# A change to a kernel

A Trainium2 kernel in Tile for eight cores. Each change is traced through the code before it is run; then its result is given, and at the end why.

## The inputs

From the reference program:

~~~python
D_MODEL = 2048
BATCH = 1
SEQ = 256
DEPTH = 1
CHUNK = 64
Q_BLOCK = 128
MIX_WIDTH = D_MODEL
ATTN_WIDTH = MIX_WIDTH // 2
RET_WIDTH = MIX_WIDTH - ATTN_WIDTH
ATTN_HEADS = 8
HEAD_DIM = ATTN_WIDTH // ATTN_HEADS
KV_HEADS = 2
KV_WIDTH = KV_HEADS * HEAD_DIM
IDX_HEADS = 16
IDX_DIM = 64
TOPK_MAX = 256
RET_HEADS = 8
RET_DK = RET_WIDTH // RET_HEADS
RET_DV = RET_WIDTH // RET_HEADS
ROT_BASE = 10000.0
N_GROUPS = 4
EXPERTS_PER_GROUP = 8
N_EXPERTS = N_GROUPS * EXPERTS_PER_GROUP
TOP_EXPERTS = 2
EXPERT_FF = D_MODEL // 4
EPS = 1e-6
IN_SPLITS = (ATTN_WIDTH, KV_WIDTH, KV_WIDTH,
             IDX_HEADS * IDX_DIM, IDX_DIM, IDX_HEADS,
             RET_WIDTH, RET_WIDTH, RET_WIDTH, RET_WIDTH)
IN_WIDTH = sum(IN_SPLITS)
kernel_name = "hybrid_dsa_retention_hmoe"
_drawn_inputs = setup_float32
def setup_float32(seed: int = 0) -> dict:
    key = jax.random.key(0)
    ks = jax.random.split(key, 16)
    f32 = jnp.float32
    def nrm(k, shape, fan_in):
        return jax.random.normal(k, shape, f32) * (fan_in ** -0.5)
    def gain(k, shape):
        return 1.0 + 0.01 * jax.random.normal(k, shape, f32)
    return {
        "x": jax.random.normal(ks[0], (BATCH, SEQ, D_MODEL), f32),
        "norm1_g": gain(ks[1], (DEPTH, D_MODEL)),
        "w_in": nrm(ks[2], (DEPTH, D_MODEL, IN_WIDTH), D_MODEL),
        "q_norm_g": gain(ks[3], (DEPTH, HEAD_DIM)),
        "k_norm_g": gain(ks[4], (DEPTH, HEAD_DIM)),
        "idx_k_ln_w": gain(ks[5], (DEPTH, IDX_DIM)),
        "idx_k_ln_b": 0.01 * jax.random.normal(ks[6], (DEPTH, IDX_DIM), f32),
        "ret_norm_g": gain(ks[7], (DEPTH, RET_WIDTH)),
        "w_out": nrm(ks[8], (DEPTH, MIX_WIDTH, D_MODEL), MIX_WIDTH),
        "norm2_g": gain(ks[9], (DEPTH, D_MODEL)),
        "w_group": nrm(ks[10], (DEPTH, D_MODEL, N_GROUPS), D_MODEL),
        "w_router": nrm(ks[11], (DEPTH, N_GROUPS, D_MODEL, EXPERTS_PER_GROUP), D_MODEL),
        "w1": nrm(ks[12], (DEPTH, N_EXPERTS, D_MODEL, EXPERT_FF), D_MODEL),
        "w3": nrm(ks[13], (DEPTH, N_EXPERTS, D_MODEL, EXPERT_FF), D_MODEL),
        "w2": nrm(ks[14], (DEPTH, N_EXPERTS, EXPERT_FF, D_MODEL), EXPERT_FF),
    }
def setup_float32(seed=0):
    import zlib
    import numpy as np
    out = dict(_drawn_inputs(seed))
    spreads = {}
    factors = {'q_norm_g': 5.297,
     'k_norm_g': 6.074,
     'idx_k_ln_b': 4.309,
     'ret_norm_g': 4.447,
     'norm2_g': 3.047}
    for name, (base, spread) in spreads.items():
        noise = np.random.default_rng([zlib.crc32(name.encode()), seed]).standard_normal(out[name].shape)
        drawn = base * np.exp(spread * noise) if base else spread * noise
        out[name] = __import__('jax').numpy.asarray(drawn.astype(out[name].dtype))
    for name, factor in factors.items():
        out[name] = (out[name] * factor).astype(out[name].dtype)
    return out
def setup_inputs():
    return {k: jnp.asarray(v).astype(jnp.bfloat16) for k, v in setup_float32(0).items()}
~~~

## The kernel

This version passes the check below. Parts that the changes do not touch are left out, as marked.

~~~python
import ml_dtypes
import numpy as np
import concourse.bass as bass
from concourse import mybir
from concourse.replica_groups import get_cc_xor_peer_info
F32 = mybir.dt.float32
BF16 = mybir.dt.bfloat16
A = mybir.AluOpType
AF = mybir.ActivationFunctionType
AX = mybir.AxisListType
BF16_NP = ml_dtypes.bfloat16
GROUPS = [list(range(8))]
EPS = 1e-6
NEG = -1.0e30
DEPTH = 4
CAP = 32
def input_shard_spec():
    return {}
def _tables():
    half = 64
    inv = (1.0 / (np.float32(10000.0) ** np.linspace(0.0, 1.0, half, dtype=np.float32))).astype(np.float32)
    ang = (np.arange(256, dtype=np.float32)[:, None] * inv[None, :]).astype(np.float32)
    c, s = np.cos(ang.astype(np.float64)), np.sin(ang.astype(np.float64))
    rot = np.stack([c, s]).reshape(2, 2, 128, 64).transpose(2, 0, 1, 3).reshape(128, 256).astype(np.float32)
    lg = np.log1p(-np.exp2(-5.0 - np.arange(8)))
    core = []
    for r in range(8):
        sel = np.zeros((128, 2, 32), np.float32)
        for q in range(32):
            t = 32 * r + q
            sel[t % 128, t // 128, q] = 1.0
        vis = np.where(np.arange(4) <= r // 2, 0.0, NEG)
        vis = np.broadcast_to(vis, (128, 4))
        n = np.arange(256).reshape(2, 128).T
        gq = np.exp(lg[r] * n)
        gk = np.exp(-lg[r] * n) * 128.0 ** -0.5
        core.append(np.concatenate([sel.reshape(128, 64), vis, gq, gk], 1).astype(np.float32))
    return rot, np.stack(core)
C_ID, C_ONE, C_CAU, C_G4, C_IO, C_F32, C_UP, C_SS, C_SH = 0, 128, 256, 384, 512, 544, 544, 672, 736
K_SEL, K_VIS, K_GQ, K_GK, K_N = 0, 64, 68, 70, 72
def kernel(tc, ins, outs):
    nc = tc.nc
    V, S, PE, G = nc.vector, nc.scalar, nc.tensor, nc.gpsimd
    rot_np, core_np = _tables()
    rot_d = nc.inline_tensor(rot_np, "tab_rot")
    core_d = nc.inline_tensor(core_np, "tab_core")
    pid = nc.partition_id()
    x_d = ins["x"][0]
    win = ins["w_in"][0]
    wout_d = ins["w_out"][0]
    with tc.sbuf_pool(name="sb", bufs=1) as sb, tc.psum_pool(name="pp", bufs=6) as pp, tc.psum_pool(name="pq", bufs=1) as pq:
        def T(name, shape, dt, off):
            return sb.tile(shape, dt, name=name, offset=off)
        def PS(shape, dt=F32, own=None):
            if own is None:
                full = pp.tile([128, 512], F32, name="bank", tag="bank")
            else:
                full = pq.tile([128, 512], F32, name=own, tag=own)
            n = int(np.prod(shape[1:]))
            if dt == F32:
                ap = full[0:shape[0], 0:n]
            else:
                ap = full[:].bitcast(dt)[0:shape[0], 0:n]
            if len(shape) == 3:
                ap = ap.rearrange("p (a b) -> p a b", a=shape[1])
            elif len(shape) == 4:
                ap = ap.rearrange("p (a b c) -> p a b c", a=shape[1], b=shape[2])
            return ap
        WB = 16384
        W0 = 65152
        wt = []
        for e in range(4):
            where = [W0 + (3 * e + i) * WB for i in range(3)] if e < 3 else [None, W0, None]
            wt.append([T(f"w{i}_{e}", [128, 16, 512] if i < 2 else [128, 4, 2048], BF16, where[i]) if where[i] is not None else None for i in range(3)])
        w2c = T("w2c", [128, 8, 4, 256], BF16, W0 + WB)
        split = [T("w0_3a", [128, 8, 512], BF16, 9216), T("w0_3b", [128, 8, 512], BF16, 30720)]
        def wcols(e, i, a, b):
            if e == 3 and i == 0:
                return split[a // 8][:, a % 8:a % 8 + b - a, :]
            return wt[e][i][:, a:b, :]
        E2 = W0 + 2 * 3 * WB
        xth = T("xth", [128, 16, 256], BF16, E2)
        xtl = T("xtl", [128, 16, 256], BF16, E2 + 8192)
        wr = T("wr", [128, 16, 512], BF16, E2 + 16384)
        o = E2 + 2 * WB
        qi = T("qi", [128, 8, 64], F32, o)
        tqs = T("tqs", [128, 256], F32, o + 2048)
        kT = T("kT", [128, 2, 256], F32, o + 3072)
        kTs = T("kTs", [128, 512], F32, o + 5120)
        ikn = T("ikn", [128, 2, 128], F32, o + 7168)
        ikT = T("ikT", [128, 256], F32, o + 8192)
        rd = T("rd", [128, 4, 256], F32, o + 9216)
        sc = T("sc", [128, 256], F32, o + 13312)
        mb = T("mb", [128, 256], F32, o + 14336)
        m8 = T("m8", [128, 8], F32, o + 15360)
        cstb = T("cstb", [128, C_SH], BF16, 0)
        cst = T("cst", [128, C_F32], F32, 1472)
        csn = T("csn", [128, 256], F32, 3648)
        cor = T("cor", [128, K_N], F32, 5696)
        vecT = T("vecT", [128, 32], F32, 5984)
        wrt = T("wrt", [128, 2, 36], F32, 6112)
        st = T("st", [128, 64], F32, 6400)
        st2 = T("st2", [128, 64], F32, 6656)
        g2b = T("g2b", [128, 256], F32, 6912)
        vrw2 = T("vrw2", [8, 128], BF16, 8896)
        vrow = T("vrow", [32, 128], BF16, 7936)
        wrb = T("wrb", [128, 4, 2, 8], BF16, 8192)
        wgb = T("wgb", [128, 2, 4], BF16, 8320)
        g2r = T("g2r", [1, 256], BF16, 8352)
        g2p = T("g2p", [128, 2], BF16, 9152)
# ... lines 111 to 131 left out
        with nc.allow_low_precision("bf16 hi/lo pairs and expert activations"):
            V.memset(warm[:], 0.0)
            V.memset(cstb[:], 1.0)
            ident = cst[:, C_ID:C_ID + 128]
            ones = cst[:, C_ONE:C_ONE + 128]
            identb = cstb[:, C_ID:C_ID + 128]
# ... lines 138 to 145 left out
            G.memset(ones, 1.0)
            G.tensor_copy(ident, identb)
            G.tensor_tensor(ssb, identb[:, 0:64], identb[:, 64:128], A.add)
            G.tensor_tensor(g4[:, 0:64], ident[:, 0:64], ident[:, 64:128], A.add)
            G.tensor_tensor(g4[:, 0:32], g4[:, 0:32], g4[:, 32:64], A.add)
            for i in range(1, 4):
# ... lines 152 to 158 left out
            def load_cols(w, start, n):
                nc.sync.dma_start(out=w[:], in_=win[:, bass.ds(start, n)].rearrange("(j p) f -> p j f", p=128))
            stream = []
            small = [
                (cor[:], core_d[bass.ds(pid, 1), :, :].rearrange("o p f -> p (o f)")),
                (vrw2[2:3, :].rearrange("p (r d) -> p r d", r=2), ins["idx_k_ln_w"][:, :].unsqueeze(1).broadcast_to([1, 2, 64])),
                (vrw2[3:4, :].rearrange("p (r d) -> p r d", r=2), ins["idx_k_ln_b"][:, :].unsqueeze(1).broadcast_to([1, 2, 64])),
                (vrw2[0:1, :], ins["q_norm_g"][:, :]),
                (vrw2[1:2, :], ins["k_norm_g"][:, :]),
                (vrw2[4:5, :], ins["ret_norm_g"][:, bass.ds(pid * 128, 128)]),
                (csn[:], rot_d[:, :]),
                (g2p[:], ins["norm2_g"][0, bass.ds(pid * 256, 256)].rearrange("(p a) -> p a", a=2)),
                (g2r[:], ins["norm2_g"][:, bass.ds(pid * 256, 256)]),
                (wgb[:], ins["w_group"][0, bass.ds(pid * 256, 256), :].rearrange("(p a) g -> p a g", a=2)),
                (wrb[:], ins["w_router"][0, :, bass.ds(pid * 256, 256), :].rearrange("g (p a) e -> p g a e", a=2)),
            ]
            def load_small():
                if small:
                    out, in_ = small.pop(0)
                    nc.sync.dma_start(out=out, in_=in_)
            def put(out, in_):
                d = nc.sync.dma_start(out=out, in_=in_)
                if len(stream) >= DEPTH:
                    tc.add_manual_dep(d.ins, stream[-DEPTH].ins.name, mybir.DependencyInfo(mybir.DependencyClass.Sync, mybir.DependencyReason.DATA))
                stream.append(d)
                load_small()
            load_cols(wk, pid * 74 + (pid // 7) * 1018 + 1024, 80)
            load_small()
            for c in range(2):
                nc.sync.dma_start(out=wqi[:, 8 * c:8 * c + 8, :], in_=win[1024 * c:1024 * c + 1024, bass.ds((pid % 4) * 256 + (pid // 4) * 1536, 256)].rearrange("(j p) f -> p j f", p=128))
                load_small()
            G.tensor_copy(xsl[:], xt[:, :, bass.ds(pid * 256, 256)])
            for c in range(4):
                for h in range(2):
                    put(wr[:, 4 * c:4 * c + 4, 256 * h:256 * h + 256], win[512 * c:512 * c + 512, bass.ds((pid // 2) * 256 + (pid % 2) * 2048 + 2640 + 1024 * h, 256)].rearrange("(j p) f -> p j f", p=128))
            def load_expert(e, which=(0, 1, 2)):
                for i in which:
                    load_part(e, i)
            def load_part(e, i, chunks=range(8)):
                src = ins[("w1", "w3", "w2")[i]][0, bass.ds(pid * 4 + e, 1), :, :].rearrange("o (j p) f -> p (o j) f", p=128)
                for c in chunks:
                    if i < 2:
                        put(wcols(e, i, 2 * c, 2 * c + 2), src[:, 2 * c:2 * c + 2, :])
                    else:
                        n, f = c // 2, 2 * (c % 2)
                        put(wt[e][i][:, f:f + 2, 512 * n:512 * n + 512], src[:, f:f + 2, 512 * n:512 * n + 512])
            def load_w2c():
                for r in range(4):
                    put(w2c[:, r], ins["w2"][0, 4 * r + 3, :, bass.ds(pid * 256, 256)].rearrange("(j p) f -> p j f", p=128))
                last = ins["w2"][0, 16:32, :, bass.ds(pid * 256, 256)].rearrange("(r e) f c -> e f r c", e=4)
                for f in range(4):
                    put(w2c[:, 4:8, f, :], last[3, 128 * f:128 * f + 128])
            def keep_warm(n):
                fill = PS([128, 512])
                for _ in range(n):
                    PE.matmul(fill, cstb[:, 0:128], cstb[:, 128:640], start=True, stop=True)
            junk = T("junk", [128, 2048], BF16, 30720)
            S.preload_act_table_set("natural_log_exp_and_others")
            eps_t = st[:, 63:64]
            V.memset(eps_t, EPS)
            def rsqrt(out, in_, scale, refine=None):
                S.activation(out, in_, AF.Ln, bias=eps_t, scale=scale)
                S.activation(out, out, AF.Exp, scale=-0.5)
            def sigmoid(out, in_):
                S.activation(out, in_, AF.Exp, scale=-1.0)
                V.tensor_scalar(out, out, 1.0, 1.0e18, A.add, A.min)
                S.activation(out, out, AF.Ln)
                S.activation(out, out, AF.Exp, scale=-1.0)
            def late(i, anchor=None):
                tc.add_manual_dep(i.ins, (anchor or last_x).ins.name, mybir.DependencyInfo(mybir.DependencyClass.NoSync, mybir.DependencyReason.DATA))
            vps = PS([128, 16], BF16)
            PE.transpose(vps, vrow[0:16, :], identb[0:16, 0:16])
            V.tensor_copy(vecT[:, 0:16], vps)
            g1T, qg, kg, lnw, lnb, rg_ = vecT[:, 0:16], vecT[:, 16:17], vecT[:, 17:18], vecT[:, 18:19], vecT[:, 19:20], vecT[:, 20:21]
            S.activation(junk[:], xt[:, 0, :], AF.Square, accum_out=st[:, 0:1])
            for k in range(16):
                tp = PS([128, 256], BF16)
                for t in range(2):
                    PE.transpose(tp[:, 128 * t:128 * t + 128], xt[:, t, 128 * k:128 * k + 128], identb)
                last_h = S.activation(xth[:, k, :], tp, AF.Copy, scale=g1T[:, k:k + 1])
                last_x = V.scalar_tensor_tensor(xtl[:, k, :], tp, g1T[:, k:k + 1], xth[:, k, :], A.mult, A.subtract)
            late(S.activation(junk[:], xt[:, 1, :], AF.Square, accum_out=st[:, 1:2]), last_h)
            rsqrt(st[:, 2:4], st[:, 0:2], 1.0 / 2048)
            V.tensor_scalar(st[:, 4:6], st[:, 0:2], EPS / 2048, EPS * EPS, A.mult, A.add)
            rstd1 = [st[:, 2:3], st[:, 3:4]]
            def project(w, n, evac):
                ps = [PS([128, n]) for _ in range(2)]
                for k in range(16):
                    for t in range(2):
                        for h, xx in enumerate((xth, xtl)):
                            PE.matmul(ps[t], xx[:, k, 128 * t:128 * t + 128], w[:, k, :], start=(k == 0 and h == 0), stop=(k == 15 and h == 1))
                for t in range(2):
                    evac(t, ps[t])
            def ag(dst, src, pat):
                with tc.collective(replica_groups=GROUPS, alternate_barrier_sems=True, shared_outs=[dst], sems=1) as cc:
                    (sem,) = cc.sems
                    inc = cc.remote_dma_broadcast_einops(dst, src, remote_sem=sem, repeat=pat)
                    cc.wait_inc(sem, inc, acquire=[dst])
            def a2a(dst, src, pat):
                with tc.collective(replica_groups=GROUPS, alternate_barrier_sems=True, shared_outs=[dst], sems=1) as cc:
                    (sem,) = cc.sems
                    inc = cc.remote_dma_broadcast_einops(dst, src, remote_sem=sem, rearrange=pat)
                    cc.wait_inc(sem, inc, acquire=[dst])
            load_expert(0)
            def evacK(t, ps):
                S.activation(pjK[:, t, :], ps, AF.Copy, scale=rstd1[t])
            mid_engines = {mybir.EngineType.PE, mybir.EngineType.DVE, mybir.EngineType.Activation}
            def project_qi(b):
                ps = PS([128, 256])
                for k in range(16):
                    for h, xx in enumerate((xth, xtl)):
                        PE.matmul(ps, wqi[:, k, 128 * b:128 * b + 128], xx[:, k, :], start=(k == 0 and h == 0), stop=(k == 15 and h == 1))
                V.tensor_copy(qis[:, :, b, :], ps.rearrange("p (s q) -> p s q", s=8))
            project(wk, 80, evacK)
            ag(recvK[:], pjK[:], "R p t c -> S p t (R c)")
            for b in range(2):
                project_qi(b)
            a2a(qi[:], qis[:].rearrange("p s b q -> p s (b q)"), "R p S f -> S p R f")
            wo_src = wout_d[:, bass.ds(pid * 256, 256)].rearrange("(j p) f -> p j f", p=128)
            for c in range(4):
                put(wo[:, 4 * c:4 * c + 4, :], wo_src[:, 4 * c:4 * c + 4, :])
            load_expert(1)
            csq = T("csq", [128, 2, 2, 2, 64], F32, 13312)
            sel = cor[:, K_SEL:K_SEL + 64].rearrange("p (t q) -> p t q", t=2)
            rep = T("rep", [128, 2, 4, 32], F32, o + 2048)
            rps = [PS([128, 512], own=f"rp{t}") for t in range(2)]
            ret_left = [(k, t, h) for t in range(2) for k in range(16) for h in range(2)]
            def ret_mm(n):
                for _ in range(min(n, len(ret_left))):
                    k, t, h = ret_left.pop(0)
                    PE.matmul(rps[t], (xth, xtl)[h][:, k, 128 * t:128 * t + 128], wr[:, k, :], start=(k == 0 and h == 0), stop=(k == 15 and h == 1), skip_group_check=True)
            bst = st2[:, 0:12].rearrange("p (t s) -> p t s", t=2)
            mv = st2[:, 12:16].rearrange("p (t s) -> p t s", t=2)
            vis = cor[:, K_VIS:K_VIS + 4]
            with tc.manual_schedule(engines=mid_engines):
                vps2 = PS([128, 5], BF16)
                PE.transpose(vps2, vrw2[0:5, :], identb[0:5, 0:5])
                V.tensor_copy(vecT[:, 16:21], vps2)
                for t in range(2):
                    V.tensor_copy(rep[:, t], sel[:, t].unsqueeze(1).broadcast_to([128, 4, 32]))
                    V.tensor_scalar(sele[:, t, :], sel[:, t, :], st[:, 4 + t:5 + t], None, A.mult)
                ret_mm(6)
                wps = PS([128, 16])
                for t in range(2):
                    PE.matmul(wps, rep[:, t].rearrange("p a b -> p (a b)"), recvK[:, t, 624:640], start=(t == 0), stop=(t == 1))
                for t in range(2):
                    V.bn_stats(bst[:, t], recvK[:, t, 560:624])
                    V.bn_aggr(mv[:, t], bst[:, t])
                rsqrt(st2[:, 16:18], mv[:, :, 1], 1.0)
                V.tensor_scalar(st2[:, 28:30], mv[:, :, 1], EPS, None, A.add)
                for p4 in range(4):
                    src = wps[32 * p4:32 * p4 + 32, :].rearrange("p (h q o) -> p q o h", h=2, q=4, o=2)[:, p4]
                    V.tensor_scalar(wsel[32 * p4:32 * p4 + 32, :].rearrange("p (o h) -> p o h", o=2), src, 1.0 / 32.0, None, A.mult)
                V.tensor_tensor(st2[:, 30:32], st2[:, 16:18], st2[:, 16:18], A.mult)
                V.tensor_tensor(st2[:, 30:32], st2[:, 30:32], st2[:, 28:30], A.mult)
                V.tensor_scalar(st2[:, 30:32], st2[:, 30:32], -0.5, 1.5, A.mult, A.add)
                V.tensor_tensor(st2[:, 16:18], st2[:, 16:18], st2[:, 30:32], A.mult)
                S.copy(kvc[:].rearrange("p t (r c) -> p t r c", r=7), recvK[:].rearrange("p t (r c) -> p t r c", r=8)[:, :, 0:7, 0:74])
                eps_ = PS([128, 32])
                for t in range(2):
                    PE.matmul(eps_, ones, sele[:, t, :], start=(t == 0), stop=(t == 1))
                ret_mm(6)
                kps = PS([128, 256])
                for t in range(2):
                    for d in range(2):
                        V.tensor_scalar(ikn[:, t, 64 * d:64 * d + 64], recvK[:, t, 560:624], mv[:, t, 0:1], st2[:, 16 + t:17 + t], A.subtract, A.mult)
                    PE.transpose(kps[:, 128 * t:128 * t + 128], ikn[:, t, :], ident)
                V.tensor_scalar(ikT[:], kps, lnw, lnb, A.mult, A.add)
                V.tensor_copy(eB[:], eps_)
                ktp = PS([128, 2, 256])
                for g in range(2):
                    for t in range(2):
                        PE.transpose(ktp[:, g, 128 * t:128 * t + 128], kvc[:, t, 128 * g:128 * g + 128], ident)
                ret_mm(1)
                dps = [PS([128, 2, 256]) for _ in range(2)]
                for od in range(2):
                    for hf in range(2):
                        PE.matmul(dps[od][:, hf, :], qi[64 * od:64 * od + 64, 4 + 2 * hf:6 + 2 * hf, :].rearrange("p a b -> p (a b)"), ikT[64 * od:64 * od + 64, :], start=True, stop=True)
                ktf, ktsf, ktpf = kT[:].rearrange("p a b -> p (a b)"), kTs[:], ktp.rearrange("p a b -> p (a b)")
                S.activation(ktsf, ktpf, AF.Square)
                S.copy(ktf, ktpf)
                for od in range(2):
                    for hf in range(2):
                        i = 2 * od + hf
                        V.tensor_scalar(rd[:, i, :], dps[od][:, hf, :], 0.0, wsel[:, i:i + 1], A.max, A.mult)
                ret_mm(4)
                nk = PS([128, 512])
                PE.matmul(nk, ones, ktsf, start=True, stop=True)
                sps = PS([128, 256])
                for i in range(4):
                    PE.matmul(sps, g4, rd[:, i, :], start=(i == 0), stop=(i == 3))
                rsqrt(ktsf, nk, 1.0 / 128)
                ret_mm(20)
                tqf, tqsf = qi[:, 0:4, :].rearrange("p a b -> p (a b)"), tqs[:]
                S.activation(tqsf, tqf, AF.Square)
                nq = PS([128, 256])
                PE.matmul(nq, ones, tqsf, start=True, stop=True)
                V.tensor_tensor(sc[:].rearrange("p (c k) -> p c k", c=4), sps.rearrange("p (c k) -> p c k", c=4), vis.unsqueeze(2).broadcast_to([128, 4, 64]), A.add)
                for r in range(8):
                    V.max(m8[:], sc[:])
                    V.match_replace(sc[:], m8[:], sc[:], -3.0e38)
                V.tensor_scalar(mb[:], sc[:], -2.0e38, NEG, A.is_gt, A.mult)
                V.scalar_tensor_tensor(tqsf.rearrange("p (a b) -> p a b", a=8), nq.rearrange("p (a b) -> p a b", a=8), 1.0 / 128, eB[:].unsqueeze(1).broadcast_to([128, 8, 32]), A.mult, A.add)
                S.activation(tqsf, tqsf, AF.Ln)
                S.activation(tqsf, tqsf, AF.Exp, scale=-0.5)
                V.scalar_tensor_tensor(ktf, ktf, kg, ktsf, A.mult, A.mult)
                V.scalar_tensor_tensor(tqf, tqf, qg, tqsf, A.mult, A.mult)
                ret_mm(12)
                sp = PS([128, 2, 256])
                for g in range(2):
                    PE.matmul(sp[:, g, :], qi[:, 2 * g:2 * g + 2, :].rearrange("p a b -> p (a b)"), kT[:, g, :], start=True, stop=True)
                ret_mm(64)
                def evac_ret(t):
                    src = rps[t].rearrange("p (k h f) -> p k h f", k=2, h=2)
                    V.tensor_scalar(rsrc[:, t, :, :], src[:, :, bass.ds((pid + 1) % 2, 1), :].rearrange("p k o f -> p k (o f)"), rstd1[t], None, A.mult)
                    S.activation(rbuf[:, 0, t, :, :], src[:, :, bass.ds(pid % 2, 1), :].rearrange("p k o f -> p k (o f)"), AF.Copy, scale=rstd1[t])
                evac_ret(0)
                sm = T("sm", [128, 2, 256], F32, o + 5120)
# ... lines 377 to 382 left out
                for g in range(2):
                    V.tensor_scalar(pr[:, g, :], pr[:, g, :], st2[:, 24 + g:25 + g], None, A.mult)
                for i in range(2):
                    for t in range(2):
                        V.tensor_scalar(csq[:, i, :, t, :], csn[:].rearrange("p (c t d) -> p c t d", c=2, t=2)[:, :, t, :], cor[:, K_GQ + 2 * i + t:K_GQ + 2 * i + t + 1], None, A.mult)
                evac_ret(1)
                ptp = PS([128, 2, 2, 128])
                for kt in range(2):
                    for g in range(2):
                        PE.transpose(ptp[:, kt, g, :], pr[:, g, 128 * kt:128 * kt + 128], ident)
                pT = T("pT", [128, 2, 2, 128], F32, o + 11264)
                S.copy(pT[:], ptp)
# ... lines 395 to 402 left out
            with tc.collective(replica_groups=GROUPS, alternate_barrier_sems=True, shared_outs=[theirs], sems=1) as cc:
                for arm in tc.SwitchCoreId([mybir.EngineType.Pool]):
                    peer = get_cc_xor_peer_info(arm.logical, 1, node_id_4=arm.node_id_4)
                    cc.remote_dma(theirs, rsrc[:].rearrange("p t k f -> p (t k f)"), remote_sem=cc.sems[0], pid=peer.peer_pid, routing_id=peer.peer_routing_id, dma_engine_mask=peer.peer_dma_mask)
                cc.wait_inc(cc.sems[0], 16, acquire=[theirs])
            recvC = T("recvC", [128, 8, 512], BF16, 38912)
# ... lines 409 to 417 left out
            with tc.manual_schedule(engines=mid_engines):
                def mine(ti):
                    return rbuf[:, bass.ds((pid + ti // 2) % 2, 1), :, ti % 2, :].rearrange("p o t c -> p (o t) c")
                rth = T("rth", [128, 2, 128], F32, 27648 + 512)
                S.activation(rth[:], mine(3), AF.Exp, scale=-1.0)
# ... lines 423 to 428 left out
                for i, (rv, r1, r2) in enumerate(rot):
# ... lines 430 to 432 left out
                    for t in range(2):
                        PE.transpose(rtp[:, 128 * t:128 * t + 128], ro1[:, i, t, :], ident)
                    S.copy(rqk[:, i, :], rtp)
                V.tensor_scalar(rth[:], rth[:], 1.0, 1.0e18, A.add, A.min)
# ... lines 437 to 452 left out
                PE.matmul(rop[:, 0, :], inn[:, 0:128], rr[:, 0, 0, :], start=True, stop=True)
                PE.matmul(rop[:, 1, :], inn[:, 128:256], rr[:, 0, 0, :], start=True, stop=False)
                PE.matmul(rop[:, 1, :], inn[:, 256:384], rr[:, 0, 1, :], start=False, stop=True)
                rsq = T("rsq", [128, 2, 128], F32, 36864)
                for t in range(2):
# ... lines 458 to 462 left out
                for t in range(2):
                    V.scalar_tensor_tensor(rs2[:, t, :], rop[:, t, :], st2[:, 34 + t:35 + t], rth[:, t, :], A.mult, A.mult)
                    PE.transpose(rot_[:, t, :], rs2[:, t, :], ident)
                rotf = rot_.rearrange("p t c -> p (t c)")
                S.activation(sB[:, 0, :], rotf, AF.Copy, scale=rg_)
                V.scalar_tensor_tensor(sB[:, 1, :], rotf, rg_, sB[:, 0, :], A.mult, A.subtract)
                mps = [PS([128, 256], own=f"rp{t}") for t in range(2)]
                for h in range(8):
                    for l in range(2):
                        for r in range(8):
                            j = 32 * (r % 4)
                            PE.matmul(mps[r // 4][j:j + 32, :], rC[:, r, l, h, :], wo[:, h, :], start=(h == 0 and l == 0), stop=False, tile_position=(0, j), skip_group_check=True)
                keep_warm(5)
            inc = cc.remote_dma_broadcast_einops(recvD[:], sB[:].rearrange("p a b -> p (a b)"), remote_sem=cc.sems[1], repeat="R p f -> S p R f")
            cc.wait_inc(cc.sems[1], inc, acquire=[recvD[:]])
            cd.__exit__(None, None, None)
            rD = recvD[:].rearrange("p r (l n) -> p r l n", l=2)
            load_part(3, 0)
# ... lines 481 to 486 left out
            with tc.manual_schedule(engines=mid_engines):
                left = [(t, r, l) for t in range(2) for r in range(8) for l in range(2)]
                def out_mm(n):
                    for _ in range(n):
                        t, r, l = left.pop(0)
                        PE.matmul(mps[t], rD[:, r, l, 128 * t:128 * t + 128], wo[:, 8 + r, :], start=False, stop=(r == 7 and l == 1), skip_group_check=True)
                xtp = [PS([128, 2, 128]) for _ in range(2)]
                lps = PS([128, 2, 36])
                def gain(t):
                    V.tensor_tensor(x2[:, t, :], mps[t], xsl[:, t, :], A.add)
                    S.activation(junk2[:], x2[:, t, :], AF.Square, accum_out=Lp[:, t, 36:37])
                def turn(t):
                    for d in range(2):
                        PE.transpose(xtp[t][:, d, :], x2[:, t, :].rearrange("p (c a) -> p a c", a=2)[:, d, :], ident)
                    S.copy(xg2T[:, t, :], xtp[t].rearrange("p d c -> p (d c)"))
                def logits(t):
                    for d in range(2):
                        PE.matmul(lps[:, t, :], xg2T[:, t, 128 * d:128 * d + 128], wrt[:, d, :], start=(d == 0), stop=(d == 1))
# ... lines 505 to 532 left out
            for t in range(2):
                V.tensor_scalar(Ls[:, t, 0:36], Ls[:, t, 0:36], rt[:, t:t + 1], None, A.mult)
            lg = Ls[:, :, 0:4]
            V.tensor_reduce(rt[:, 2:4], lg, AX.X, A.max)
# ... lines 537 to 557 left out
            PE.matmul(pps[:, 0, :], upb, selb[:, 0, :], start=True, stop=True)
            PE.matmul(pps[:, 1, :], oneb, selb[:, 0, :], start=True, stop=False)
            PE.matmul(pps[:, 1, :], upb, selb[:, 1, :], start=False, stop=True)
            cps = PS([128, 32])
            for t in range(2):
# ... lines 563 to 568 left out
            for t in range(2):
                V.tensor_copy(pos_o[:, t, :], posm[:, t, bass.ds(pid * 4, 4)])
                V.tensor_tensor(go[:, t], pos_o[:, t, :].unsqueeze(2).broadcast_to([128, 4, 32]), iota1.unsqueeze(1).broadcast_to([128, 4, 32]), A.is_equal)
                V.tensor_scalar(go[:, t], go[:, t], rt[:, t:t + 1], None, A.mult)
            cnt = T("cnt", [128, 33], mybir.dt.int32, 3648)
            cntf = T("cntf", [128, 33], F32, 3648 + 256)
# ... lines 575 to 591 left out
            def s1_mm(e):
                pa = PS([128, 512])
                for k in range(8):
                    for kh in range(2):
                        for w in range(2):
                            j = 2 * kh + w
                            PE.matmul(pa[32 * j:32 * j + 32, :], XgT[:, 8 * kh + k, 32 * e:32 * e + 32], wcols(e, w, 8 * kh + k, 8 * kh + k + 1)[:, 0, :], start=(k == 0), stop=(k == 7), tile_position=(0, 32 * j))
                S.copy(ab[e % 2][:], pa)
            def s1_act(e):
                i = e % 2
                pt = PS([128, 4, 64])
                for f in range(4):
                    PE.matmul(pt[:, f, :], ab[i][:, 128 * f:128 * f + 128], ssb, start=True, stop=True)
                V.tensor_copy(tb[i][:], pt[:, :, 32:64])
                sigmoid(th[i][:], pt[:, :, 0:32])
                V.tensor_tensor(tb[i][:], tb[i][:], pt[:, :, 0:32], A.mult)
                V.tensor_tensor(mid[e][:], th[i][:], tb[i][:], A.mult)
            def stage2(Y, ns):
                for n in ns:
                    py = PS([96, 512])
                    for f in range(4):
                        for e in range(3):
                            PE.matmul(py[32 * e:32 * e + 32, :], mid[e][:, f, :], wt[e][2][:, f, 512 * n:512 * n + 512], start=(f == 0), stop=(f == 3), tile_position=(0, 32 * e))
                    if n % 2:
                        S.copy(Y[:, 512 * n:512 * n + 512], py)
                    else:
                        V.tensor_copy(Y[:, 512 * n:512 * n + 512], py)
            CG = T("CG", [128, 2, 32, 32], BF16, 47104)
            for t in range(2):
                V.tensor_tensor(CG[:, t], posm[:, t, :].unsqueeze(2).broadcast_to([128, 32, 32]), iota1.unsqueeze(1).broadcast_to([128, 32, 32]), A.is_equal)
                G.tensor_tensor(CG[:, t], CG[:, t], comb[:, t, :].unsqueeze(2).broadcast_to([128, 32, 32]), A.mult)
            CG3 = T("CG3", [128, 2, 8, 32], BF16, 51712)
            for t in range(2):
                G.tensor_copy(CG3[:, t], CG[:, t].rearrange("p (r e) s -> p r e s", r=8)[:, :, 3, :])
            B = W0 + 3 * WB
            with tc.manual_schedule(engines=mid_engines):
                s1_mm(0)
                s1_mm(1)
                s1_act(0)
            load_part(3, 1)
            load_part(2, 2, range(6, 8))
            load_w2c()
            with tc.manual_schedule(engines=mid_engines):
                s1_mm(2)
                s1_act(1)
            recvM = T("recvM", [128, 8, 4, 32], BF16, B + 8192)
            Yc = T("Yc", [128, 2, 256], BF16, B + 12288)
            CT3 = T("CT3", [128, 2, 256], BF16, B + 14336)
            recvY = T("recvY", [96, 8, 256], BF16, B + 20480)
            CT = T("CT", [96, 8, 256], BF16, 21504)
            def transposed(dst, n, src):
                for h in range(4):
                    cp = PS([n, 2, 256], BF16)
                    for r in range(2):
                        for t in range(2):
                            PE.transpose(cp[:, r, 128 * t:128 * t + 128], src(2 * h + r, t), identb)
                    S.copy(dst[:, 2 * h:2 * h + 2, :], cp)
            with tc.manual_schedule(engines=mid_engines):
                s1_act(2)
                transposed(CT, 96, lambda r, t: CG[:, t, 4 * r:4 * r + 3, :].rearrange("p e s -> p (e s)"))
                Y = T("Y", [96, 2048], BF16, 47104)
                stage2(Y, range(3))
            fp = [PS([128, 256], own=f"rp{t}") for t in range(2)]
            with tc.collective(replica_groups=GROUPS, alternate_barrier_sems=True, shared_outs=[recvY[:], recvM[:]], sems=2) as cc:
                sy, sm_ = cc.sems
                with tc.manual_schedule(engines=mid_engines):
                    cp = PS([128, 2, 256], BF16)
                    for g in range(2):
                        for t in range(2):
                            PE.transpose(cp[:, g, 128 * t:128 * t + 128], CG3[:, t, 4 * g:4 * g + 4, :].rearrange("p e s -> p (e s)"), identb)
                    S.copy(CT3[:], cp)
                    s1_mm(3)
                    s1_act(3)
                    stage2(Y, range(3, 4))
                    keep_warm(9)
                im = cc.remote_dma_broadcast_einops(recvM[:].rearrange("p r f s -> p r (f s)"), mid[3][:].rearrange("p f s -> p (f s)"), remote_sem=sm_, repeat="R p f -> S p R f")
                iy = cc.remote_dma_broadcast_einops(recvY[:], Y[:].rearrange("p (s c) -> p s c", s=8), remote_sem=sy, rearrange="R p S c -> S p R c")
                cc.wait_inc(sy, iy, acquire=[recvY[:]])
                cc.wait_inc(sm_, im, acquire=[recvM[:]])
            def share(g, f):
                for j in range(4):
                    PE.matmul(py[g][32 * j:32 * j + 32, :], recvM[:, 4 * g + j, f, :], w2c[:, 4 * g + j, f, :], start=(f == 0), stop=(f == 3), tile_position=(0, 32 * j))
            def settle(g):
                S.copy(Yc[:, g, :], py[g])
            with tc.manual_schedule(engines=mid_engines):
                py = [PS([128, 256]) for _ in range(2)]
                for f in range(4):
                    share(0, f)
                settle(0)
                for t in range(2):
                    for r in range(8):
                        PE.matmul(fp[t], CT[:, r, 128 * t:128 * t + 128], recvY[:, r, :], start=(r == 0), stop=False, skip_group_check=True)
                for f in range(3):
                    share(1, f)
                for t in range(2):
                    PE.matmul(fp[t], CT3[:, 0, 128 * t:128 * t + 128], Yc[:, 0, :], start=False, stop=False, skip_group_check=True)
                share(1, 3)
                settle(1)
            recvF = [T(f"recvF{t}", [128, 2048], BF16, B + 4096 * t) for t in range(2)]
            with tc.collective(replica_groups=GROUPS, alternate_barrier_sems=True, shared_outs=[recvF[0][:], recvF[1][:]], sems=2) as cc:
                incs = []
                for t in range(2):
                    PE.matmul(fp[t], CT3[:, 1, 128 * t:128 * t + 128], Yc[:, 1, :], start=False, stop=True, skip_group_check=True)
                    V.tensor_tensor(fin[:, t, :], fp[t], x2[:, t, :], A.add)
                    incs.append(cc.remote_dma_broadcast_einops(recvF[t][:], fin[:, t, :], remote_sem=cc.sems[t], repeat="R p c -> S p (R c)"))
                for t in range(2):
                    cc.wait_inc(cc.sems[t], incs[t], acquire=[recvF[t][:]])
            for t in range(2):
                eng = nc.sync if t == 0 else S
                eng.dma_start(out=outs[0][0, 128 * t:128 * t + 128, :], in_=recvF[t][:])
            INT_OK = "a count of at most 256 tokens"
            most = nc.values_load(cnt[0:1, 0:1], min_val=0, max_val=256, skip_runtime_bounds_check_because=INT_OK)
            with tc.If(most > CAP):
                FX = T("FX", [128, 2, 2048], BF16, W0)
                FT = T("FT", [128, 16, 256], BF16, W0 + 8192)
                fw = [T(f"fw{i}", [128, 16, 512] if i < 2 else [128, 4, 2048], BF16, W0 + (WB, 2 * WB, 6 * WB)[i]) for i in range(3)]
                acc = T("acc", [128, 2, 2048], F32, W0 + 5 * WB)
                outb = T("outb", [128, 2, 2048], BF16, W0 + 7 * WB)
                sg = T("sg", [128, 512], F32, 9216)
                fm = T("fm", [128, 512], BF16, 11264)
                fmT = T("fmT", [128, 4, 128], BF16, 12288)
                ow = T("ow", [128, 2, 32], F32, 13312)
                oc = T("oc", [128, 2], F32, 13568)
                V.tensor_scalar(ow[:], posm[:], float(CAP), None, A.is_gt)
                V.tensor_tensor(ow[:], ow[:], comb[:], A.mult)
                for t in range(2):
                    V.tensor_scalar(FX[:, t, :], recvX[:, t, :], rt[:, t:t + 1], None, A.mult)
                    V.tensor_copy(acc[:, t, :], recvF[t][:])
                for k in range(16):
                    tp = PS([128, 256], BF16)
                    for t in range(2):
                        PE.transpose(tp[:, 128 * t:128 * t + 128], FX[:, t, 128 * k:128 * k + 128], identb)
                    S.copy(FT[:, k, :], tp)
                with tc.For_i(0, 32) as e:
                    n_e = nc.values_load(cnt[0:1, bass.ds(e + 1, 1)], min_val=0, max_val=256, skip_runtime_bounds_check_because=INT_OK)
                    with tc.If(n_e > CAP):
                        for i in range(3):
                            src = ins[("w1", "w3", "w2")[i]][0, bass.ds(e, 1), :, :].rearrange("o (j p) f -> p (o j) f", p=128)
                            nc.sync.dma_start(out=fw[i][:], in_=src)
                        V.tensor_copy(oc[:], ow[:, :, bass.ds(e, 1)].rearrange("p t o -> p (t o)"))
                        for t in range(2):
                            hp = [PS([128, 512]) for _ in range(2)]
                            for i in range(2):
                                for k in range(16):
                                    PE.matmul(hp[i], FT[:, k, 128 * t:128 * t + 128], fw[i][:, k, :], start=(k == 0), stop=(k == 15))
                            S.activation(sg[:], hp[0], AF.Exp, scale=-1.0)
                            V.tensor_scalar(sg[:], sg[:], 1.0, None, A.add)
                            V.reciprocal(sg[:], sg[:])
                            V.tensor_tensor(sg[:], sg[:], hp[0], A.mult)
                            V.tensor_tensor(sg[:], sg[:], hp[1], A.mult)
                            V.tensor_scalar(fm[:], sg[:], oc[:, t:t + 1], None, A.mult)
                            tp = PS([128, 4, 128], BF16)
                            for f in range(4):
                                PE.transpose(tp[:, f, :], fm[:, 128 * f:128 * f + 128], identb)
                            V.tensor_copy(fmT[:], tp)
                            for n in range(4):
                                yp = PS([128, 512])
                                for f in range(4):
                                    PE.matmul(yp, fmT[:, f, :], fw[2][:, f, 512 * n:512 * n + 512], start=(f == 0), stop=(f == 3))
                                V.tensor_tensor(acc[:, t, 512 * n:512 * n + 512], acc[:, t, 512 * n:512 * n + 512], yp, A.add)
                for t in range(2):
                    S.copy(outb[:, t, :], acc[:, t, :])
                    nc.sync.dma_start(out=outs[0][0, 128 * t:128 * t + 128, :], in_=outb[:, t, :])
~~~

## The check

Each version is built for the chip and then run in the instruction-level simulator with its race detector on. The run must end, and the outputs must be finite and agree with the reference within bounds. A version can fail by a data race, a semaphore race, a deadlock, NaN or inf, wrong values, a read of memory that it has not written, or a refusal by the build. The simulator fills memory that was never written with NaN and refuses most reads of bytes that still belong to an earlier tile. Tile gives a tile its slot at its first write; tiles of one tag take their slots in the order in which the code first writes them, while other ready work may be reordered; a deadlock over slots is found when the kernel is built. The race detector takes semaphore waits and drains, with what follows from them, as order. Queue order serves between TensorE's matmuls and transposes, except in the row-tile case below; on another engine it does not order a compute instruction's write after an earlier compute instruction's read, whatever the distance. It also counts as data races, when nothing orders them, two engines on one PSUM bank and 32-partition quadrant, reads included; two matmuls from different row tiles of one tiling mode into one bank and quadrant; and two Pool instructions in which different Q7 cores both read or both write the same 16 partitions, the cores being counted from each operand's start partition. A wait on an engine's compute instruction covers its earlier compute instructions. Most reads of SBUF or PSUM bytes last written under another tensor's name are refused, padding included.

## Change 1, to the kernel above

~~~diff
--- before.py
+++ after.py
@@ -25,19 +25,17 @@
     lg = np.log1p(-np.exp2(-5.0 - np.arange(8)))
     core = []
     for r in range(8):
-        sel = np.zeros((128, 2, 32), np.float32)
-        for q in range(32):
-            t = 32 * r + q
-            sel[t % 128, t // 128, q] = 1.0
+        half_of = np.zeros((128, 2), np.float32)
+        half_of[:, r // 4] = 1.0
         vis = np.where(np.arange(4) <= r // 2, 0.0, NEG)
         vis = np.broadcast_to(vis, (128, 4))
         n = np.arange(256).reshape(2, 128).T
         gq = np.exp(lg[r] * n)
         gk = np.exp(-lg[r] * n) * 128.0 ** -0.5
-        core.append(np.concatenate([sel.reshape(128, 64), vis, gq, gk], 1).astype(np.float32))
+        core.append(np.concatenate([half_of, vis, gq, gk], 1).astype(np.float32))
     return rot, np.stack(core)
 C_ID, C_ONE, C_CAU, C_G4, C_IO, C_F32, C_UP, C_SS, C_SH = 0, 128, 256, 384, 512, 544, 544, 672, 736
-K_SEL, K_VIS, K_GQ, K_GK, K_N = 0, 64, 68, 70, 72
+K_SEL, K_VIS, K_GQ, K_GK, K_N = 0, 2, 6, 8, 10
 def kernel(tc, ins, outs):
     nc = tc.nc
     V, S, PE, G = nc.vector, nc.scalar, nc.tensor, nc.gpsimd
@@ -279,7 +277,9 @@
                 put(wo[:, 4 * c:4 * c + 4, :], wo_src[:, 4 * c:4 * c + 4, :])
             load_expert(1)
             csq = T("csq", [128, 2, 2, 2, 64], F32, 13312)
-            sel = cor[:, K_SEL:K_SEL + 64].rearrange("p (t q) -> p t q", t=2)
+            sel = T("sel", [128, 2, 32], F32, 5728)
+            for t in range(2):
+                G.tensor_scalar(sel[:, t, :], ident[:, bass.ds((pid % 4) * 32, 32)], cor[:, K_SEL + t:K_SEL + t + 1], None, A.mult)
             rep = T("rep", [128, 2, 4, 32], F32, o + 2048)
             rps = [PS([128, 512], own=f"rp{t}") for t in range(2)]
             ret_left = [(k, t, h) for t in range(2) for k in range(16) for h in range(2)]
@@ -681,10 +681,10 @@
                 for t in range(2):
                     for r in range(8):
                         PE.matmul(fp[t], CT[:, r, 128 * t:128 * t + 128], recvY[:, r, :], start=(r == 0), stop=False, skip_group_check=True)
+                for t in range(2):
+                    PE.matmul(fp[t], CT3[:, 0, 128 * t:128 * t + 128], Yc[:, 0, :], start=False, stop=False, skip_group_check=True)
                 for f in range(3):
                     share(1, f)
-                for t in range(2):
-                    PE.matmul(fp[t], CT3[:, 0, 128 * t:128 * t + 128], Yc[:, 0, :], start=False, stop=False, skip_group_check=True)
                 share(1, 3)
                 settle(1)
             recvF = [T(f"recvF{t}", [128, 2048], BF16, B + 4096 * t) for t in range(2)]
~~~

### Trace

1. The diff, in order.
   - `_tables()`: the one-hot `sel` (64 columns) becomes `half_of` (2 columns), so a core row is 2 + 4 + 2 + 2 = 10 floats.
   - `K_SEL, K_VIS, K_GQ, K_GK, K_N = 0, 2, 6, 8, 10`. Through `K_N` this resizes `cor = T("cor", [128, K_N], F32, 5696)`.
   - `sel` stops being a view of `cor` and becomes a tile, `T("sel", [128, 2, 32], F32, 5728)`. Two `G.tensor_scalar` instructions write it from `ident` and `cor`.
   - Near the end, the two `fp[t]` matmuls on `CT3[:, 0, ...]` and `Yc[:, 0, :]` move ahead of the `share(1, f)` loop for f = 0..2. They touch banks rp0, rp1 and py[1].

2. Table values. Formerly `t = 32 * r + q` set `sel[t % 128, t // 128, q]`. For r = 0 the ones are at partitions 0..31 of half 0; for r = 3 at 96..127 of half 0; for r = 4 at 0..31 of half 1; for r = 7 at 96..127 of half 1. The new form takes `ident[:, bass.ds((pid % 4) * 32, 32)]`, whose column q is one at partition 32*(r%4)+q, and multiplies it by `half_of[:, t]`, which is one only for t = r // 4. For r = 5 that is partitions 32..63, half 1, and the old t = 160 + q gives the same. The largest start is 96, so the slice ends at 128, inside `ident`. The values agree.

3. Column indices. The concatenation gives half_of 0..1, vis 2..5, gq 6..7 and gk 8..9. `vis = cor[:, K_VIS:K_VIS + 4]` reads 2..5. `csq` reads `K_GQ + 2 * i + t`: 6 and 7 for i = 0, 8 and 9 for i = 1. All lie inside ten columns and mean what they meant before. The DMA source `core_d[bass.ds(pid, 1), :, :]` takes its width from the array, 10, equal to `cor`.

4. Operands of the new Pool instructions. `sel`, `ident` and `cor` are all in SBUF, so the ban on PSUM for GpSimd does not touch them. All are F32 and start at partition 0, and the scalar is [128, 1]. `ident` is written by `G.tensor_copy(ident, identb)`. Each Q7 core reads the 16 partitions that it wrote itself, so stale bytes from another core are not possible here. The legality question closes on these operands.

5. Where does `sel` lie? Before, `cor` took 72 * 4 = 288 bytes, 5696..5984, ending exactly where `vecT` starts (5984). Now `cor` takes 10 * 4 = 40 bytes, 5696..5736, before any padding. `sel` takes 2 * 32 * 4 = 256 bytes, 5728..5984. The upper end fits against `vecT`. The lower end does not clear `cor`: 5728 is 5696 + 32, room for eight floats, and `cor` has ten. Bytes 5728..5736 belong to both, and they are `cor` columns 8 and 9, the two `gk` columns. With padding to 32 bytes `cor` would reach 5760, so the overlap only widens.

6. Is sharing bytes harmless, as with other tiles placed by offset? `rep` at `o + 2048` covers `tqs` at the same offset. There the last reads of `rep` (the `wps` matmuls) stand before the first write of `tqs` (`S.activation(tqsf, tqf, AF.Square)`), so one lifetime ends before the other begins. The same holds for `kTs` and `sm` at `o + 5120`: `ktsf` is last read in the `ktf` scaling, ahead of the use of `sm`. The test is therefore whether `cor` is finished when `sel` is first written.

7. The accesses of `cor`, in code order.
   - The DMA from `small` writes it.
   - `G.tensor_scalar(sel[:, 0, :], ..., cor[:, 0:1], ...)` reads it and is itself the first write of `sel`.
   - The t = 1 instruction reads `cor[:, 1:2]`.
   - The `sc` addition reads `vis`.
   - The four `csq` instructions read columns 6, 7, 8 and 9.

   The tile takes its slot at its first write, and that slot is free only once every accessor of `cor` is done. The first `sel` instruction is one of those accessors, so it would have to finish before it may start.

8. Could the circle be broken by reordering? The later readers make a second one. Inside `tc.manual_schedule(engines=mid_engines)` the Vector engine's order is fixed: `V.tensor_copy(rep[:, t], sel[:, t]...)` comes first, and the `vis` addition and the `csq` instructions come later. The release of `cor` needs the `csq` instructions, they stand behind the `rep` copies, and those copies need `sel`, which needs the release. Scheduling freedom outside that block cannot lift either circle.

9. Would the result differ if the bytes were simply shared? For t = 0 the write covers 5728..5856, columns 8 and 9 of `cor` among them. The `csq` read at i = 1 would then meet bytes last written under the name `sel`, which is refused at the read. Even unrefused, `gk` would be replaced by zeros and ones. No reading of the overlap leaves the kernel sound; the slot circle is met first, at the build.

10. The moved `fp` matmuls. `Yc[:, 0, :]` is written by `settle(0)`, which still precedes them. `CT3` was written in the preceding block. `fp[t]` was opened by `start=(r == 0)` on `CT` and stays open until `stop=True` on `Yc[:, 1, :]`. `share(1, ...)` writes py[1], a different bank from rp0 and rp1. Only TensorE order changes, and PE may wait longer on the `settle(0)` copy. This is a cost in time and closes without a fault.

11. Weighing. The table rewrite, the new indices, the Pool operands and the moved matmuls hold. The certain fault is the eight bytes shared by `cor` and `sel`, on every core and every schedule: the instruction that first writes `sel` reads `cor` and needs its release, and later reads of `cor` wait behind readers of `sel`. The forecast is a slot deadlock reported when the kernel is built. A refused read of `cor` columns 8 and 9 is the next most likely form.

Verdict before the run: it deadlocks (chance of passing: 4 in 100).

### Result

The version deadlocked.

~~~text
concourse.bass_interp.DeadlockException: Deadlock detected!
Tile sel_515 (needed by I-516, InstTensorScalarPtr from kernel.py::282) is waiting for a slot of tag 'offset=5728 bytes=256 bufs=1 align_bytes=32' of pool 'sb' (bufs=1); live tiles on the bytes of that tag's free slots: cor_139.
Tile w0_2_116 (needed by I-1234, InstDMACopy from kernel.py::178) is waiting for a slot of tag 'offset=163456 bytes=16384 bufs=1 align_bytes=32' of pool 'sb' (bufs=1); live tiles on the bytes of that tag's free slots: xth_123, xtl_124.
If tiles on the same bytes must be live at the same time, give one of them other bytes, for example with offset= or a larger ring window.
Core 0, ins I-526, InstTensorCopy from kernel.py::298 deadlocked waiting for instruction I-516, InstTensorScalarPtr from kernel.py::282 to complete in instruction I-526
Core 0, ins I-527, InstTensorScalarPtr from kernel.py::299 deadlocked waiting for instruction I-516, InstTensorScalarPtr from kernel.py::282 to complete in instruction I-527
Core 0, ins I-527, InstTensorScalarPtr from kernel.py::299 deadlocked waiting for instruction I-526, InstTensorCopy from kernel.py::298 to start in instruction I-527
Core 0, ins I-528, InstTensorCopy from kernel.py::298 deadlocked waiting for instruction I-517, InstTensorScalarPtr from kernel.py::282 to complete in instruction I-528
Core 0, ins I-528, InstTensorCopy from kernel.py::298 deadlocked waiting for instruction I-527, InstTensorScalarPtr from kernel.py::299 to start in instruction I-528
Core 0, ins I-529, InstTensorScalarPtr from kernel.py::299 deadlocked waiting for instruction I-517, InstTensorScalarPtr from kernel.py::282 to complete in instruction I-529
Core 0, ins I-529, InstTensorScalarPtr from kernel.py::299 deadlocked waiting for instruction I-528, InstTensorCopy from kernel.py::298 to start in instruction I-529
[cut]
~~~

## Trying a fix

Steps 5, 7 and 8 found this: `sel_515` waits at offset 5728 for `cor_139`; I-526 waits for I-516. Only 224 bytes lie between padded `cor` and `vecT`. One-hot `sel` in BF16 needs 128 and stays exact. The message is cut.

~~~diff
--- before.py
+++ after.py
@@ -278,5 +278,5 @@
             load_expert(1)
             csq = T("csq", [128, 2, 2, 2, 64], F32, 13312)
-            sel = T("sel", [128, 2, 32], F32, 5728)
+            sel = T("sel", [128, 2, 32], BF16, 5760)
             for t in range(2):
                 G.tensor_scalar(sel[:, t, :], ident[:, bass.ds((pid % 4) * 32, 32)], cor[:, K_SEL + t:K_SEL + t + 1], None, A.mult)
~~~

`cor` with padding ends at 5760, and `sel` then takes 5760..5888, inside the bytes that the old `cor` held, so neither waits for the other. Zeros and ones are exact in BF16, and the copies into `rep` and the scaling into `sele` can convert them. The remaining risks are a left-out use of `sel` that needs F32 and a refusal of the mixed types on Pool; both look unlikely. Chance of passing: 90 in 100.

The patched version passed the check.

The run confirms the patch, though the patched version was not run on a chip. It cures the fault: `cor` and `sel` no longer share bytes, and the one changed line adds no order. The table rewrite, both Pool instructions and the moved `fp` matmuls stay. It gives up only the F32 type of `sel`, whose values are 0 and 1. The run did not test the moved matmuls alone. No step had named the second waiting tile, `w0_2_116`. It waits for `xth` and `xtl`, which later `ret_mm` matmuls read. Those stand behind the `wps` matmuls in TensorE's fixed order, and the `wps` matmuls need `rep` and so `sel`.

## Why change 1 failed

A tile placed by offset gets its bytes at its first write, and only once every access of the earlier tile on them is done. So an instruction that first writes the new tile may not read the old one, and no access that still keeps the old tile live may stand behind a reader of the new one. Before the change `sel` was a view of `cor`: one tile of 288 bytes, ending where `vecT` starts, with no second slot to wait for.

On a chip. The build stops while the instructions are being ordered, so no program exists and nothing reaches a chip.

The trace in hindsight. The forecast was right, by the true cause. Steps 5 and 7 decided it, and step 6's test of lifetimes was the right one. One slip is in step 1: the two moved `fp[t]` matmuls touch rp0 and rp1, while py[1] is written by the `share(1, f)` loop that they pass, as step 10 has it.

Steps 2 and 3, on the table values and column indices, agree with the patched version, which keeps the new tables, the `ident` slice and the `K_` indices. It also keeps both Pool instructions of step 4 with the same inputs, so that step is borne out except that the output is now BF16. The failing run stopped at the build, so the refused read that step 9 held as an alternative was not reached. Step 10's moved matmuls were not reached by the failing run either; the patched version passes with them in the moved place.

To carry over. When a tile is placed by offset into space freed by shrinking another, add up the old tile's new end in bytes, padding included. If the two still overlap, no access of the old tile may be made by the instruction that first writes the new tile, or wait for that instruction, directly or through others.
